# A change to a kernel

A Trainium2 kernel in raw Bass. Each change is traced through the code before it is run; then its result is given, and at the end why.

## The inputs

From the reference program:

~~~python
D_MODEL = 2048
BATCH = 1
SEQ = 256
DEPTH = 1
DEC_BATCH = 8
DEC_SEQ = 4
PAST_LEN = 2048
PAGE_SIZE = 128
N_MEM = 256
D_MIX = D_MODEL
D_A = D_MIX // 4
D_B = D_MIX // 4
D_C = D_MIX // 2
CONV_A_WIDTH = 31
S5_GROUP = 16
S5_GROUPS = D_B // S5_GROUP
S5_STATE = 64
SSD_HEAD_DIM = 64
SSD_HEADS = D_C // SSD_HEAD_DIM
SSD_GROUPS = 2
SSD_HPG = SSD_HEADS // SSD_GROUPS
SSD_STATE = 128
SSD_CONV_WIDTH = 4
SSD_CHUNK = 128
D_XBC = D_C + 2 * SSD_GROUPS * SSD_STATE
D_IN = 2 * D_A + D_B + D_C + D_XBC + SSD_HEADS
IN_SPLITS = (D_A, 2 * D_A, 2 * D_A + D_B, 2 * D_A + D_B + D_C, 2 * D_A + D_B + D_C + D_XBC)
XA_HEADS = 4
XA_HEAD_DIM = D_MODEL // XA_HEADS
D_FF = 5504
FFN_CONV_WIDTH = 3
EPS = 1e-6
kernel_name = "hymba_style_conv_s5_ssd_hybrid_step"
~~~

The reference program's inputs, by name, type and shape:

~~~text
x_prompt: float32 [1, 256, 2048]
x_sample: float32 [8, 4, 2048]
mem_prompt: float32 [1, 256, 2048]
cache_mem_k: float32 [1, 8, 256, 4, 512]
cache_mem_v: float32 [1, 8, 256, 4, 512]
state_conv_a: float32 [1, 8, 30, 512]
state_s5_re: float32 [1, 8, 32, 64]
state_s5_im: float32 [1, 8, 32, 64]
state_conv_c: float32 [1, 8, 3, 1536]
state_ssd: float32 [1, 8, 16, 64, 128]
state_ffn_conv: float32 [1, 8, 2, 5504]
norm_mix_w: float32 [1, 2048]
w_in: float32 [1, 2048, 4112]
conv_a_w: float32 [1, 31, 512]
conv_a_b: float32 [1, 512]
ln_a_w: float32 [1, 512]
ln_a_b: float32 [1, 512]
s5_lam_re: float32 [1, 32, 64]
s5_lam_im: float32 [1, 32, 64]
s5_log_dt: float32 [1, 32]
s5_b_re: float32 [1, 32, 64, 16]
s5_b_im: float32 [1, 32, 64, 16]
s5_c_re: float32 [1, 32, 16, 64]
s5_c_im: float32 [1, 32, 16, 64]
s5_d: float32 [1, 512]
s5_glu_w: float32 [1, 512, 512]
s5_glu_b: float32 [1, 512]
conv_c_w: float32 [1, 4, 1536]
conv_c_b: float32 [1, 1536]
ssd_dt_bias: float32 [1, 16]
ssd_a_log: float32 [1, 16]
ssd_d: float32 [1, 16]
ssd_norm_w: float32 [1, 1024]
w_out: float32 [1, 2048, 2048]
norm_xa_w: float32 [1, 2048]
norm_mem_w: float32 [1, 2048]
xa_wq: float32 [1, 2048, 2048]
xa_wk: float32 [1, 2048, 2048]
xa_wv: float32 [1, 2048, 2048]
xa_wo: float32 [1, 2048, 2048]
norm_ffn_w: float32 [1, 2048]
ffn_w_gate: float32 [1, 2048, 5504]
ffn_w_up: float32 [1, 2048, 5504]
ffn_conv_w: float32 [1, 3, 5504]
ffn_conv_b: float32 [1, 5504]
ffn_w_down: float32 [1, 5504, 2048]
final_norm_w: float32 [2048]
~~~

## The kernel

This version passes the check below. Parts that the changes do not touch are left out, as marked.

~~~python
import math
from contextlib import ExitStack
import concourse.bass as bass
from concourse import mybir
F32 = mybir.dt.float32
F32R = mybir.dt.float32r
ALU = mybir.AluOpType
ACT = mybir.ActivationFunctionType
AX = mybir.AxisListType
P = 128
D = 2048
KT = D // P
NP, NB, NL = 256, 8, 4
NS = NB * NL
T = NP + NS
# ... lines 16 to 28 left out
NH, HP, NST = 16, 64, 128
YT = NH * HP // P
XH, XD = 4, 512
# ... lines 32 to 43 left out
SERIES = {
# ... lines 45 to 51 left out
    "dve_mixers": (("centred", 4), ("conf_read", 1), ("conf_scaled", 4), ("cat_a", 4), ("tok_read", 3),
# ... lines 53 to 60 left out
    before = 0
# ... lines 62 to 75 left out
def hymba_step(nc, I, O):
    ctx = ExitStack()
    sems = {}
    def S(name):
        name = PLACE.get(name, (name, 0))[0]
        if name not in sems:
            sems[name] = ctx.enter_context(nc.semaphore(name))
        return sems[name]
    def at(name, count):
        return S(name), count + PLACE.get(name, (name, 0))[1]
    def alloc(stack, name, shape, dt=F32):
        return stack.enter_context(nc.sbuf_tensor(name, shape, dt))
    with ctx:
        def sb(name, shape, dt=F32):
            return alloc(ctx, name, shape, dt)
        ident = sb("ident", [P, P])
        ones = sb("ones", [P, P])
# ... lines 93 to 98 stand in the diff
        segmask = sb("segmask", [NH, T])
        prm = sb("prm", [P, 120 + 104 + 124])
        lev = ExitStack()
        mlo = alloc(lev, "mlo", [P, KT, NM], F32R)
        lev.close()
        xT = sb("xT", [P, KT, T])
        x_spill = nc.dram_tensor("x_spill", [P, KT, T], F32, kind="Internal").ap()
        ssq = sb("ssq", [P, T])
        sqt = sb("sqt", [P, T])
        rstd = sb("rstd", [P, T])
        hbuf = sb("hbuf", [P, 2, T])
        lev = ExitStack()
        raw_lo = alloc(lev, "raw_lo", [P, 4, 1024], F32R)
        lev.close()
        raw = sb("raw", [P, 4, 1024])
        msum = sb("msum", [P, 6])
        xsum = sb("xsum", [P, 2, 3])
        pairs = sb("pairs", [P, 2])
        gcol_b = sb("gcol_b", [P, 4])
# ... lines 118 to 123 left out
        lev = ExitStack()
# ... lines 125 to 130 left out
        lev = ExitStack()
# ... lines 132 to 134 left out
        hhi = sb("hhi", [P, KT, T], F32R)
        hlo = sb("hlo", [P, KT, T], F32R)
        lev = ExitStack()
        xtok = alloc(lev, "xtok", [P, 3, D])
        lev.close()
        lev = ExitStack()
# ... lines 141 to 143 left out
        lev = ExitStack()
# ... lines 145 to 147 left out
        kT = sb("kT", [P, KT, NM])
        vtok = sb("vtok", [P, MT, D])
# ... lines 150 to 153 left out
        lev = ExitStack()
        hT = alloc(lev, "hT", [P, KT, T])
        lev.close()
        lev = ExitStack()
# ... lines 158 to 162 left out
        xc = alloc(mixers, "xc", [P, 12, T])
        wdt = alloc(mixers, "wdt", [P, KT, NH])
        dtr = alloc(mixers, "dtr", [NH, 3, T])
        tokT = alloc(mixers, "tokT", [P, 9, NH])
        diag = alloc(mixers, "diag", [NH, NH])
        hcol = alloc(mixers, "hcol", [NH, 4])
        R_DT, R_CS, R_END = [dtr[:, i, :] for i in range(3)]
        R_RAW, R_EXP, R_LN, R_W, R_T = [zs[0:NH, i, :] for i in (3, 4, 5, 6, 7)]
        lev = ExitStack()
        rows = alloc(lev, "rows", [P, 3, P])
# ... lines 173 to 180 left out
        lev = ExitStack()
# ... lines 182 to 198 left out
        lev = ExitStack()
        xdt = alloc(lev, "xdt", [P, 3, NH * HP])
        xds = alloc(lev, "xds", [P, NH * HP])
        btok = alloc(lev, "btok", [P, 3, 2, NST])
        cb = alloc(lev, "cb", [P, 2, 2, P])
        cbs = alloc(lev, "cbs", [NS, 2, NS])
        pvT = alloc(lev, "pvT", [P, NH * HP])
        ecl = alloc(lev, "ecl", [P, NH])
        dec = alloc(lev, "dec", [P, 2, NP])
        decs = alloc(lev, "decs", [NS, 2, NS])
        eb = alloc(lev, "eb", [P, P + NS])
# ... lines 210 to 216 stand in the diff
        qm = alloc(lev, "qm", [P, KT, NB, NS])
        lev.close()
        whi = sb("whi", [P, 2, 1024], F32R)
        wlo = sb("wlo", [P, 2, 1024], F32R)
        lev = ExitStack()
        over = ExitStack()
        osum = alloc(over, "osum", [P, XD])
        over.close()
# ... lines 225 to 235 left out
        lev = ExitStack()
# ... lines 237 to 241 left out
        lev = ExitStack()
# ... lines 243 to 253 left out
        lev = ExitStack()
# ... lines 255 to 265 left out
        def turned_p(t):
            flat = pTm[:, t, :, :].rearrange("p b x -> p (b x)")
            first = flat[:, 0:7 * (P + NL)].rearrange("p (b x) -> p b x", x=P + NL)[:, :, 0:P]
            src = B[6 + t][:, 0:P].rearrange("p (h b l) -> p b h l", h=XH, b=NB)
            return ((first.rearrange("p b (h c) -> p b h c", c=NS)[:, :, :, 0:NL], src[:, 0:7]),
                    (pTm[:, t, 7, :].rearrange("p (h c) -> p h c", c=NS)[:, :, NS - NL:NS], src[:, 7]))
        B = [ctx.enter_context(nc.psum_tensor(f"bank{i}", [P, 512], F32)) for i in range(8)]
        def v3(ap, n):
            return ap.rearrange("p (a b) -> p a b", b=n)
        def vsplit(ap, n):
            return ap.rearrange("p (a b) -> p a b", a=n)
        def up_sample(t):
            return v3(up[:, t, UP:UP + NB * US], US)
        def xb(t):
            return xbr_a[:, t, :] if t < 7 else xbr_b[:, t - 7, :]
        def xbr_sample(t):
            return v3(xb(t)[:, XP:XP + NB * XS], XS)
# ... lines 283 to 290 left out
        DG = 8
# ... lines 292 to 342 left out
        def _(sp):
# ... lines 344 to 346 left out
            def first_states():
# ... lines 348 to 350 left out
                def hist_load(dst, src):
                    sp.dma_start(dst, src).then_inc(S("hist_loaded"), 16)
# ... lines 353 to 448 left out
            for half in range(2):
                c0 = half * DG * P
                def down(f, j):
                    sp.wait_ge(*at("w_lo", NB_DOWN + half * FT + f - 3))
                    slot = (NB_DOWN + half * FT + j) % 4
                    src = wd[f, :, c0:c0 + DG * P] if isinstance(f, int) \
                        else wd[bass.ds(f, 1), :, c0:c0 + DG * P].rearrange("a p n -> p (a n)")
                    sp.dma_start(raw[:, slot, :], src).then_inc(S(f"raw_loaded{slot}"), 16)
# ... lines 457 to 462 left out
            for n in range(4):
                for t in range(3):
# ... lines 465 to 469 left out
                    dst = O["y_prompt"][0, t * P:(t + 1) * P, n * 512:(n + 1) * 512] if t < 2 \
                        else O["y_sample"].rearrange("b l d -> (b l) d")[:, n * 512:(n + 1) * 512]
                    sp.dma_start(dst, yst[0:w, 3 * (n % 2) + t, :]).then_inc(S(f"st_y{n % 2}"), 16)
# ... lines 473 to 475 left out
        def _(pool):
            me = Own(pool, S("pool_step"))
            me.step(pool.memset(ident[:, :], 0.0))
# ... lines 479 to 481 left out
            me.step(pool.memset(bmask[:, :], 1.0))
# ... lines 483 to 485 left out
            me.step(pool.affine_select(out=ident[:, :], in_=ident[:, :], compare_op=ALU.not_equal, fill=1.0,
# ... lines 487 to 489 left out
            vneg = v3(negs[:, :], NL)
# ... lines 491 to 509 left out
                    me.link(pool.tensor_tensor(sqt[:, :], xT[:, k, :], xT[:, k, :], ALU.mult))
                    q = pool.tensor_tensor(ssq[:, :], ssq[:, :], sqt[:, :], ALU.add)
                    if k == tiles - 1:
                        q.then_inc(S("ssq_done"), 1)
                    else:
                        me.link(q)
            for h in range(XH):
                rows_h = bmask[NS * h:NS * (h + 1), :]
                me.link(pool.affine_select(out=rows_h, in_=rows_h, compare_op=ALU.is_ge, fill=0.0,
# ... lines 519 to 524 stand in the diff
                if j >= 1:
                    pool.wait_ge(*at("s5_h", 2 * j))
                pool.tensor_tensor(hAB[:, 0, :, :], g_, tabC[:, j, :].unsqueeze(1).to_broadcast([P, 2, NP]),
                                   ALU.mult).then_inc(S("s5_prod"), 1)
                pool.tensor_tensor(hAB[:, 1, :, :], g_, tabS[:, j, :].unsqueeze(1).to_broadcast([P, 2, NP]),
                                   ALU.mult).then_inc(S("s5_prod"), 1)
            pool.wait_ge(*at("s5_hs", 1))
            for i in range(2):
                last = hsr[:, i, :, :].rearrange("p j (b l) -> p b j l", l=NL)[:, :, :, NL - 1]
                pool.tensor_copy(s0s[:, i, :].rearrange("p (b j) -> p b j", j=SJ), last).then_inc(S("s5_fin"), 1)
            me.link(pool.memset(sqt[:, :], 0.0))
            for j in range(YT):
                g = j // 4
                for h in range(2):
                    pool.wait_ge(*at("decay", 4 * j + 2 * h + 1))
                    pool.tensor_tensor(vsplit(dec[:, h, :], 2), vsplit(dec[:, h, :], 2),
                                       cb[:, :, g, :], ALU.mult).then_inc(S("mixed"), 1)
                    pool.wait_ge(*at("decay", 4 * j + 2 * h + 2))
                    pool.tensor_tensor(decs[:, h, :], decs[:, h, :], cbs[:, g, :], ALU.mult)\
                        .then_inc(S("mixed"), 1)
# ... lines 545 to 547 left out
                pool.tensor_tensor(s0[:, j % 2, :, :], s0[:, j % 2, :, :],
                                   last.unsqueeze(2).to_broadcast([P, NB, NST]), ALU.mult)\
                    .then_inc(S("s0_decayed"), 1)
            for j in range(YT):
                pool.wait_ge(*at("gated", j + 1))
                dst = ssq if j < 4 else sqt
                me.link(pool.tensor_tensor(hbuf[:, 1, :], zs[:, j, :], zs[:, j, :], ALU.mult))
                q = pool.tensor_tensor(dst[:, :], dst[:, :], hbuf[:, 1, :], ALU.add)
# ... lines 556 to 585 left out
        def _(pe):
            def mm(out, l, r, start=True, stop=True):
                return pe.matmul(out, lhsT=l, rhs=r, start=start, stop=stop)
            pe.wait_ge(*at("consts", 1))
            pe.wait_ge(*at("x_loaded", 48))
            for k in range(KT):
                bk = B[4 + k % 3]
                if k >= 3:
                    pe.wait_ge(*at("s0_turned", k - 2))
                for t in range(2):
                    pe.transpose(bk[:, t * P:(t + 1) * P], xtok[:, t, k * P:(k + 1) * P], ident[:, :])
                if k == KT - 1:
                    pe.wait_ge(*at("mix_loaded", 16))
                    pe.transpose(B[0][:, 0:KT], rows[0:KT, 0, :], ident[0:KT, 0:KT])
                pe.transpose(bk[:, NP:T], xtok[0:NS, 2, k * P:(k + 1) * P], ident[0:NS, 0:NS]).then_inc(S("s0_t"), 1)
            pe.wait_ge(*at("norm_r", 2))
            for t in range(3):
                w = P if t < 2 else NS
                q = mm(B[7][:, t * P:t * P + w], xsum[0:w, 1, t:t + 1].to_broadcast([w, P]), ident[0:w, 0:w])
            q.then_inc(S("sum_mm"), 1)
            def in_group(g, hook):
                for s in range(8):
# ... lines 608 to 610 left out
                    for m in range(GM):
                        if s == 0 and g > 0:
                            pe.wait_ge(*at("in_read", 4 * (g - 1) + m + 1))
                        for kk in range(2):
                            if g == 0 and m == 0:
                                pe.wait_ge(*at("hmix", 2 * s + kk + 1))
                            q = mm(B[m][:, 0:T], w[:, kk, m * P:(m + 1) * P], hT[:, 2 * s + kk, :],
# ... lines 618 to 626 left out
            def s5_in(j):
# ... lines 628 to 631 left out
                for i in range(2):
                    l, r = s5_lhs(i, j)
                    q = pe.matmul(B[4 + j % 2][:, i * NP:(i + 1) * NP], lhsT=l, rhs=uT[r:r + 32, j // 4, 0:NP],
                                  start=True, stop=True, tile_position=(r, 0))
                q.then_inc(S("s5_in"), 1)
            def s5_out(j):
                jt, r = j // 4, 32 * (j % 4)
                bk = B[6 + jt % 2]
# ... lines 640 to 644 left out
                for i in range(2):
                    pe.wait_ge(*at("s5_h", 2 * j + i + 1))
                    q = pe.matmul(bk[r:r + 32, 0:NP], lhsT=cT[:, i, jt, r:r + 32], rhs=hri[:, j % 2, i, :],
                                  start=i == 0, stop=i == 1, tile_position=(0, r))
                q.then_inc(S("s5_h_used"), 1)
                for i in range(2):
                    q = pe.matmul(bk[r:r + 32, NP:T], lhsT=cT[:, i, jt, r:r + 32], rhs=hsr[:, i, j, :],
                                  start=i == 0, stop=i == 1, tile_position=(0, r))
                if j % 4 == 3:
                    q.then_inc(S("s5_y"), 1)
            def conf_sum(name, src, bk):
                for t in range(4):
                    pe.wait_ge(*at(name, t + 1))
                    q = mm(B[bk][:, 0:T], ones[:, :], src[:, t, :], t == 0, t == 3)
                q.then_inc(S("conf_mm"), 1)
            def export(r):
# ... lines 661 to 665 left out
                if r == 4:
                    pe.wait_ge(*at("s5_fin", 2))
                    for i in range(2):
                        pe.transpose(B[4][0:SJ, i * P:(i + 1) * P], fin[:, i, :], ident[:, :])
                    for i in range(2):
                        q = pe.transpose(B[5][:, i * P:(i + 1) * P], s0s[:, i, :], ident[:, :])
                else:
                    for t in range(4):
                        if r == 0:
                            pe.transpose(B[4][0:HA, t * P:(t + 1) * P], up[:, t, UP - HA:UP], ident[:, :])
                        else:
                            pe.transpose(B[4][0:HC, t * P:(t + 1) * P], xb(4 * (r - 1) + t)[:, XP - HC:XP],
                                         ident[:, :])
                    for t in range(4):
                        if r == 0:
                            q = pe.transpose(B[5][0:NS, t * P:(t + 1) * P], new_a[:, t * NS:(t + 1) * NS],
                                             ident[:, :])
                        else:
                            c0 = (4 * (r - 1) + t) * NB * HC
                            q = pe.transpose(B[5][0:NB * HC, t * P:(t + 1) * P], new_c[:, c0:c0 + NB * HC],
                                             ident[:, :])
                q.then_inc(S("ex_mm"), 1)
            def glu(m):
                if m == 0:
                    pe.wait_ge(*at("glu_loaded", 16))
                bk = B[4 + m % 2]
                if m >= 2:
                    pe.wait_ge(*at("s5_gate", m - 1))
                for k in range(4):
                    if m == 0:
                        pe.wait_ge(*at("s5_gelu", k + 1))
                    q = mm(bk[:, 0:T], glu_w[:, k, m * P:(m + 1) * P], uT[:, k, :], k == 0, k == 3)
                q.then_inc(S("glu_mm"), 1)
            def hook_in(x):
                if x == 1:
                    pe.wait_ge(*at("rows_loaded", 16 * 17))
                    pe.wait_ge(*at("rows_spread", 2))
                    pe.transpose(B[6][:, 0:120], rows[0:120, 0, :], ident[0:120, 0:120])
                    pe.transpose(B[6][:, 120:224], rows[0:104, 1, :], ident[0:104, 0:104])
                    pe.transpose(B[6][:, 224:348], rows[0:124, 2, :], ident[0:124, 0:124]).then_inc(S("s0_t"), 1)
                    pe.wait_ge(*at("wdt_loaded", 16))
                    for k in range(KT):
                        pe.wait_ge(*at("hmix", k + 1))
                        q = mm(B[7][0:NH, 0:T], wdt[:, k, :], hT[:, k, :], k == 0, k == KT - 1)
                    q.then_inc(S("dt_mm"), 1)
                if x == 2:
                    pe.wait_ge(*at("s0_turned", 17))
                    pe.wait_ge(*at("hist_loaded", 16 * 9))
                    for i in range(2):
                        q = pe.transpose(B[4][:, i * P:(i + 1) * P], srow[:, i, :], ident[:, :])
                    q.then_inc(S("s0_t"), 1)
                    for c in range(2):
                        for t in range(4):
                            q = pe.transpose(B[5 + c][:, t * 120:(t + 1) * 120], harow[:, c, t * P:(t + 1) * P],
                                             ident[0:120, 0:120])
                        q.then_inc(S("s0_t"), 1)
                if x == 4:
                    pe.wait_ge(*at("s0_turned", 18))
                    for t in range(12):
                        q = pe.transpose(B[4][:, t * 24:(t + 1) * 24], hcrow[:, t * P:(t + 1) * P],
                                         ident[0:24, 0:24])
                    q.then_inc(S("s0_t"), 1)
                if x == 7:
# ... lines 729 to 731 left out
                    for i in range(4):
                        for t in range(4):
                            src = bpad[:, i, 4 * t:4 * t + 4, :].rearrange("p a b -> p (a b)") if i < 2 \
                                else cpad[:, i - 2, t, :, :].rearrange("p a b -> p (a b)")
                            q = pe.transpose(B[4 + i][:, t * P:(t + 1) * P], src, ident[:, :])
                        q.then_inc(S("s0_t"), 1)
                if x == 10:
                    pe.wait_ge(*at("s0_turned", 25))
                    pe.wait_ge(*at("in_read", 4))
                    for r in range(4):
                        for i in range(2):
                            for jt in range(4):
                                l, row = s5_lhs(i, 4 * jt + r)
                                c0 = (4 * i + jt) * NS
                                q = pe.matmul(B[4 + r][:, c0:c0 + NS], lhsT=l, rhs=uT[row:row + 32, jt, NP:T],
                                              start=True, stop=True, tile_position=(row, 0))
# ... lines 748 to 766 left out
            def turn_mem(pair):
                if pair == 0:
                    pe.wait_ge(*at("memn", 2))
                    pe.wait_ge(*at("ex_read", 10))
                elif pair == 2:
                    pe.wait_ge(*at("conf_read", 1))
                elif pair >= 4:
                    pe.wait_ge(*at("m_lo", 2 * (pair - 1)))
                for k in (2 * pair, 2 * pair + 1):
                    for t in range(MT):
                        q = pe.transpose(mem_bank(pair)[:, (k % 2) * NM + t * P:(k % 2) * NM + (t + 1) * P],
                                         mtok[:, t, k * P:(k + 1) * P], ident[:, :])
# ... lines 779 to 796 stand in the diff
                    if c == 0:
                        pe.wait_ge(*at("in_read", 32))
# ... lines 799 to 811 stand in the diff
                    for g in range(2):
                        mm(B[6][:, (2 * c + g) * P:(2 * c + g + 1) * P], xc[:, 8 + g, c * P:(c + 1) * P],
                           xc[:, 10 + g, c * P:(c + 1) * P])
                for g in range(2):
                    q = mm(B[7][0:NS, g * NS:(g + 1) * NS], xc[:, 8 + g, NP:T], xc[:, 10 + g, NP:T])
                q.then_inc(S("cb_mm"), 1)
            def chunk_state(c):
                pe.wait_ge(*at("xds", c + 1))
                pe.wait_ge(*at("btok", 3))
                if c == 0:
                    pe.wait_ge(*at("xdt", 6))
                else:
                    pe.wait_ge(*at("st_read", 2))
                for g in range(2):
                    q = mm(B[2 + g][:, :], btok[:, c, g, :], xds[:, g * 512:(g + 1) * 512])
                q.then_inc(S("st_mm"), 1)
            def final_state():
                pe.wait_ge(*at("st_read", 4))
                for j in range(YT):
                    q = pe.transpose(B[2 + j // 4][:, (j % 4) * P:(j % 4 + 1) * P], xds[:, j * P:(j + 1) * P], ident[:, :])
                q.then_inc(S("st_mm"), 1)
            def kv_group(g, hook):
                for s in range(8):
# ... lines 835 to 838 left out
                    for t in range(MT):
# ... lines 840 to 843 left out
                        for kk in range(2):
# ... lines 845 to 848 left out
                            mm(B[t][:, :], xh, wh[:, kk, :], k == 0, False)
                            mm(B[t][:, :], xh, wl[:, kk, :], False, False)
                            q = mm(B[t][:, :], xl, wh[:, kk, :], False, k == KT - 1)
# ... lines 852 to 856 left out
            def k_turn(g):
                for i in range(2):
# ... lines 859 to 861 left out
                    for d in range(2):
                        for t in range(MT):
                            c0 = g * GW + (2 * i + d) * P
                            q = pe.transpose(B[6 + i][:, d * NM + t * P:d * NM + (t + 1) * P],
                                             vtok[:, t, c0:c0 + P], ident[:, :])
                    q.then_inc(S("k_t"), 1)
            def head_bcast(h, n=P):
                return ident[0:NH, h:h + 1].to_broadcast([NH, n])
            def ssd_a(j):
                for h in range(2):
# ... lines 872 to 875 left out
                    mm(B[2 + h][:, 0:T], head_bcast(2 * j + h), R_CS).then_inc(S("abc"), 1)
                if j > 0:
                    pe.wait_ge(*at("yo_read", j))
                else:
                    pe.wait_ge(*at("tok_read", 3))
                for h in range(2):
                    q = pe.matmul(B[4][HP * h:HP * (h + 1), 0:P + NS], lhsT=head_bcast(2 * j + h, HP),
                                  rhs=R_CS[:, P:T], start=True, stop=True, tile_position=(0, HP * h))
                q.then_inc(S("ebc"), 1)
                pe.wait_ge(*at(f"s0_loaded{j % 2}", 16 * (j // 2 + 1)))
                pe.wait_ge(*at("kT_read", (2, 4, 0, 6, 8)[j]) if j < 5 and j != 2 else at("upd_read", 2 * j))
                for b in range(NB):
                    q = pe.transpose(B[6 + b // 4][:, (b % 4) * P:(b % 4 + 1) * P], s0[:, j % 2, b, :], ident[:, :])
                    if b % 4 == 3:
                        q.then_inc(S("s0_t_mm"), 1)
            def ssd_b(j):
                g = j // 4
                if j > 0:
# ... lines 894 to 909 stand in the diff
                for b in range(NB):
                    q = mm(B[4][:, 384 + NL * b:384 + NL * (b + 1)], s0T[:, b, :],
# ... lines 912 to 920 stand in the diff
                    pe.wait_ge(*at("gate_sq", g + 1))
                    if g == 0:
                        pe.wait_ge(*at("seg", 48))
                    mm(B[2 + g][:, 0:T], ones[:, :], (ssq if g == 0 else sqt)[:, :]).then_inc(S("gate_mm"), 1)
            def hook_kv(y):
                if y < 4:
                    turn_mem(4 + y)
                if y == TOKENS_AT:
# ... lines 929 to 940 left out
                if j is not None:
                    if j == 0:
                        pe.wait_ge(*at("xds", 3))
# ... lines 944 to 982 left out
            def mean_square(n):
                def after(s):
                    if s == 4:
                        pe.wait_ge(*at("ssq_done", n))
                        mm(B[4][:, 0:T], ones[:, :], ssq[:, :]).then_inc(S("sum_mm"), 1)
# ... lines 988 to 997 left out
            def scores(n):
# ... lines 999 to 1001 left out
                for d in range(4):
                    q = mm(B[n % 2][:, 0:NM], qT[:, 4 * h + d, l * P:(l + 1) * P], kT[:, 4 * h + d, :],
                           d == 0, d == 3)
                q.then_inc(S("scores"), 1)
            def p_turn(n):
# ... lines 1007 to 1009 left out
                for t in range(MT):
                    c0 = (n % 2) * NM + t * P
                    q = pe.transpose(B[2][:, c0:c0 + P], pr[:, n % 2, t * P:(t + 1) * P], ident[:, :])
                q.then_inc(S("p_t"), 1)
            def p_values(n, part=range(4)):
# ... lines 1015 to 1018 left out
                for d in part:
                    for t in range(MT):
                        c0 = (4 * h + d) * P
                        q = mm(B[4][:, d * P:(d + 1) * P], vtok[:, t, c0:c0 + P], pT[:, n % 2, t, :],
# ... lines 1023 to 1025 left out
            def turn_k(q):
# ... lines 1027 to 1029 left out
                for i in range(2):
# ... lines 1031 to 1033 left out
                    for hh in range(2):
                        for t in range(MT):
                            c0 = (4 * (2 * i + hh) + d) * P
                            x = pe.transpose(B[5 + u % 3][:, hh * NM + t * P:hh * NM + (t + 1) * P],
                                             cache(b)[:, t, c0:c0 + P], ident[:, :])
                    x.then_inc(S("kc_t"), 1)
            def sample_scores(q):
# ... lines 1041 to 1045 left out
                for h in range(XH):
                    x = pe.matmul(B[3][NS * h:NS * (h + 1), 0:NM], lhsT=qm[:, 4 * h + d, b, :],
                                  rhs=kc[:, (2 * q + h // 2) % 4, h % 2, :], start=q == 0, stop=q == KQ - 1,
                                  tile_position=(0, NS * h))
                x.then_inc(S("s_scores"), 1)
            def sample_values(b):
                pe.wait_ge(*cache_loaded(NB + b))
                for t in range(MT):
                    for h in range(XH):
                        x = pe.matmul(B[3][NS * h:NS * (h + 1), 0:XD], lhsT=pTm[:, t, b, NS * h:NS * (h + 1)],
                                      rhs=cache(NB + b)[:, t, h * XD:(h + 1) * XD],
                                      start=b == 0 and t == 0, stop=b == NB - 1 and t == MT - 1,
                                      tile_position=(0, NS * h))
# ... lines 1059 to 1075 left out
            for n in range(N_IN_K, 8 + 1):
# ... lines 1077 to 1080 left out
                if n == N_IN_K:
                    pe.wait_ge(*at("ps_norm", 1))
                    for t in range(MT):
                        x = pe.transpose(B[6 + t][:, 0:P], prs[:, t * P:(t + 1) * P], ident[:, :])
# ... lines 1085 to 1094 left out
            for d in range(4):
                x = pe.transpose(B[5][:, d * P:(d + 1) * P], osum[:, d * P:(d + 1) * P], ident[:, :])
# ... lines 1097 to 1101 left out
            def ff_columns(s):
# ... lines 1103 to 1105 left out
                for i in range(2):
                    q = pe.transpose(B[5][:, i * 86:(i + 1) * 86], frow[:, i, :], ident[0:86, 0:86])
                q.then_inc(S("ff_t"), 1)
                for r in range(2):
                    lo, hi_ = (0, 32) if r == 0 else (32, FT)
                    for t in range(lo, hi_):
                        q = pe.transpose(B[6 + r][:, (t - lo) * 16:(t - lo + 1) * 16], fhrow[:, t * P:(t + 1) * P],
                                         ident[0:16, 0:16])
# ... lines 1114 to 1127 left out
            for r in range(11):
                if r >= 8:
                    pe.wait_ge(*at("fx_read", r - 7))
                for t in range(4 * r, min(4 * r + 4, FT)):
                    q = pe.transpose(B[r % 8][0:18, (t % 4) * P:(t % 4 + 1) * P], gcol[:, t, :], ident[:, :])
# ... lines 1133 to 1183 left out
        def _(sc_):
            a = sc_.activation
            me = Own(sc_, S("act_step"))
            def row_load(dst, src):
                sc_.dma_start(dst, src).then_inc(S("rows_loaded"), 16)
            def tiles(ap):
                return ap.rearrange("(k p) -> k p", p=P)
            sc_.dma_start(rows[0:16, 0, :], tiles(I["norm_mix_w"][0])).then_inc(S("mix_loaded"), 16)
# ... lines 1192 to 1213 left out
            sc_.dma_start(hcol[:, 0:1], I["ssd_a_log"][0].unsqueeze(1)).then_inc(S("hcol_loaded"), 16)
            sc_.dma_start(hcol[:, 1:2], I["ssd_dt_bias"][0].unsqueeze(1)).then_inc(S("hcol_loaded"), 16)
# ... lines 1216 to 1232 left out
            def in_evac(g):
                for m in range(GM):
                    sc_.wait_ge(*at("in_acc", 4 * g + m + 1))
                    bk = B[m]
# ... lines 1237 to 1259 left out
            def first_tap(dst, dst_s, src, src_s, w, b, name):
                a(dst, src, ACT.Identity, scale=w, bias=b).then_inc(S(name), 1)
# ... lines 1262 to 1336 left out
            for t in range(12):
                sc_.wait_ge(*at("conv_c_taps", t + 1))
                a(xc[:, t, :], xc[:, t, :], ACT.Silu).then_inc(S("conv_c"), 1)
# ... lines 1340 to 1345 left out
            def mem_hi(k):
                sc_.wait_ge(*at("mem_t", k // 2 + 1))
                bk = B[4 + k // 2 if k < 8 else 6 + (k // 2) % 2]
# ... lines 1349 to 1396 left out
            def ssd_decay(j):
# ... lines 1398 to 1400 left out
                for h in range(2):
                    sc_.wait_ge(*at("seg", 6 * j + 3 * h + 2))
                    a(dec[:, h, :], dec[:, h, :], ACT.Exp).then_inc(S("decay"), 1)
                    sc_.wait_ge(*at("seg", 6 * j + 3 * h + 3))
                    a(decs[:, h, :], decs[:, h, :], ACT.Exp).then_inc(S("decay"), 1)
            def ssd_states(j):
# ... lines 1407 to 1413 left out
                for i in range(2):
# ... lines 1415 to 1417 left out
                    a(s0T[:, 4 * i:4 * i + 4, :], v3(B[6 + i][:, :], P), ACT.Copy).then_inc(S("s0_T"), 1)
# ... lines 1419 to 1501 left out
            def p_copy(n):
# ... lines 1503 to 1505 left out
                a(pT[:, n % 2, :, :], v3(B[2][:, (n % 2) * NM:(n % 2 + 1) * NM], P), ACT.Copy).then_inc(S("pT"), 1)
            def o_hi(n):
                h, l = divmod(n, 2)
                sc_.wait_ge(*at("pv", n + 1))
                a(hhi[:, 4 * h:4 * h + 4, l * P:(l + 1) * P], v3(B[4][:, :], P), ACT.Copy).then_inc(S("o_hi"), 1)
# ... lines 1511 to 1517 left out
            for q in range(KQ + 2):
                if q < KQ:
# ... lines 1520 to 1522 left out
                    a(kc[:, (2 * q) % 4, :, :], v3(B[5 + (2 * q) % 3][:, :], NM), ACT.Copy).then_inc(S("kc_a"), 1)
# ... lines 1524 to 1532 left out
            for n in range(N_IN_K, 8 + 1):
# ... lines 1534 to 1540 left out
                if n == N_IN_K:
                    sc_.wait_ge(*at("pTm_zero", 1))
                    sc_.wait_ge(*at("ps_t", 1))
                    for dst, src in turned_p(0):
                        a(dst, src, ACT.Copy).then_inc(S("pTm_a"), 1)
# ... lines 1546 to 1651 left out
        def _(v):
# ... lines 1653 to 1764 left out
            ts(R_RAW, B[7][0:NH, 0:T], hcol[:, 1:2], None, ALU.add).then_inc(S("dt_read"), 1)
# ... lines 1766 to 1783 left out
            for c0, n, w in ((0, 2, P), (NP, NB, NL)):
                seg_ = R_CS[:, c0:c0 + n * w].rearrange("p (a b) -> p a b", b=w)
                q = tt(R_END[:, c0:c0 + n * w].rearrange("p (a b) -> p a b", b=w),
                       seg_[:, :, w - 1:w].to_broadcast([NH, n, w]), seg_, ALU.subtract)
# ... lines 1788 to 1791 left out
            v.tensor_scalar(diag[:, :], ident[0:NH, 0:NH], hcol[:, 3:4], None, ALU.mult).then_inc(S("dt_rows"), 1)
            turned(20, *[(xbr_sample(t)[:, :, 0:HC], v3(B[4][:, t * 24:(t + 1) * 24], HC)) for t in range(12)])
            for i in range(4):
                turned(21 + i, ((bT if i < 2 else cT)[:, i % 2, :, :], v3(B[4 + i][:, :], P)))
# ... lines 1796 to 1800 left out
            while n < NP:
                er, ei = sc[:, 16, :], sc[:, 17, :]
                step = min(n, 32)
                for o in range(0, n, step):
                    e_r = er.unsqueeze(2).to_broadcast([P, SJ, step])
                    e_i = ei.unsqueeze(2).to_broadcast([P, SJ, step])
# ... lines 1807 to 1835 left out
            a_r = sc[:, 12, :].unsqueeze(2).to_broadcast([P, SJ, NB])
            a_i = sc[:, 13, :].unsqueeze(2).to_broadcast([P, SJ, NB])
# ... lines 1838 to 1873 left out
            for j in range(SJ):
                v.wait_ge(*at("s5_in", j + 1))
                ps = v3(B[4 + j % 2][:, :], NP)
                tt(tAB[:, 0, :, :], ps, tabC[:, j, :].unsqueeze(1).to_broadcast([P, 2, NP]), ALU.mult)\
                    .then_inc(S("s5_turned"), 1)
                tt(tAB[:, 1, :, :], ps, tabS[:, j, :].unsqueeze(1).to_broadcast([P, 2, NP]), ALU.mult)\
# ... lines 1880 to 1887 left out
                mag = sc[:, 14, j:j + 1].to_broadcast([P, NP])
# ... lines 1889 to 1918 left out
            for t in range(4):
# ... lines 1920 to 1922 left out
                weights = prm[:, C_CAW + 4 + t:C_CAW + 4 * WA:4].unsqueeze(1).unsqueeze(1)\
                    .to_broadcast([P, NB, NL, HA])
# ... lines 1925 to 1951 left out
            def conv_c(t):
                v.wait_ge(*at("tap_c", 2 * t + 2))
                for w in range(1, WC):
                    wc = col(C_CCW + 12 * w + t)
                    me.step(stt(xc[:, t, 0:NP], xb(t)[:, w:w + NP], wc, xc[:, t, 0:NP], ALU.mult, ALU.add))
                    vs = vsplit(xc[:, t, NP:T], NB)
# ... lines 1958 to 1980 left out
            def mem_lo(k):
                v.wait_ge(*at("m_hi", k - k % 2 + 2))
                bk = B[4 + k // 2 if k < 8 else 6 + (k // 2) % 2]
                stt(mlo[:, k, :], bk[:, (k % 2) * NM:(k % 2 + 1) * NM], col(C_MEM + k), mhi[:, k, :].bitcast(F32),
# ... lines 1985 to 1993 left out
            for k in range(2, 8):
                mem_lo(k)
            def per_head(q, c, w, h0=0, n=NH):
                return tokT[0:w, 3 * q + c, h0:h0 + n].unsqueeze(2).to_broadcast([w, n, HP])
            def token_columns():
                v.wait_ge(*at("st_s5", 64))
                v.wait_ge(*at("st_conv_a", 32))
                v.wait_ge(*at("st_conv_c", 96))
# ... lines 2002 to 2013 stand in the diff
                       per_head(0, c, w, 8 * hf, 8), ALU.mult).then_inc(S("xdt"), 1)
                v.wait_ge(*at("b_t", c + 1))
                v.tensor_copy(btok[0:w, c, :, :], v3(B[5][0:w, 0:2 * P], P)).then_inc(S("btok"), 1)
                if c == 2:
                    v.wait_ge(*at("xdt", 6))
                    tt(v3(xds[:, :], HP), v3(xdt[:, 0, :], HP), per_head(2, 0, P), ALU.mult).then_inc(S("xds"), 1)
            def chunk_state(c):
                v.wait_ge(*at("st_mm", c + 1))
                if c == 0:
                    for g in range(2):
                        v.tensor_copy(pvT[:, g * 512:(g + 1) * 512], B[2 + g][:, :]).then_inc(S("st_read"), 1)
                    tt(v3(xds[:, :], HP), v3(xdt[:, 1, :], HP), per_head(2, 1, P), ALU.mult).then_inc(S("xds"), 1)
                else:
                    v.wait_ge(*at("st_read", 2))
                    me.link(tt(v3(xds[:, :], HP), v3(pvT[:, :], HP), ecl[:, :].unsqueeze(2).to_broadcast([P, NH, HP]),
                               ALU.mult))
                    for g in range(2):
                        part = xds[:, g * 512:(g + 1) * 512]
                        tt(part, B[2 + g][:, :], part, ALU.add).then_inc(S("st_read"), 1)
            def final_state():
                v.wait_ge(*at("st_mm", 3))
# ... lines 2035 to 2042 stand in the diff
                    .then_inc(S("cb_read"), 1)
# ... lines 2044 to 2051 stand in the diff
                    v.wait_ge(*at("abc", hd + 1))
                    if j > 0:
                        v.wait_ge(*at("y_mm", 2 * (j - 1) + h + 1))
                    for c in range(2):
                        stt(dec[:, h, c * P:(c + 1) * P], B[2 + h][:, c * P:(c + 1) * P],
                            tokT[:, 3 + c, hd:hd + 1], negmask[:, :], ALU.subtract, ALU.add).then_inc(S("seg"), 1)
                    stt(decs[:, h, :], B[2 + h][0:NS, NP:T], tokT[0:NS, 5, hd:hd + 1], negs[:, :],
                        ALU.subtract, ALU.add).then_inc(S("seg"), 1)
            def ssd_b(j):
                v.wait_ge(*at("yo_mm", j + 1))
                tt(yo[:, :], B[4][:, 256:256 + P + NS], eb[:, :], ALU.mult).then_inc(S("yo_read"), 1)
                me.link(stt(hbuf[:, 0, :], xc[:, j, :], col(C_SSDD + j), B[5][:, 0:T], ALU.mult, ALU.add))
# ... lines 2064 to 2066 left out
            def ssd_update(j):
                v.wait_ge(*at("upd_mm", j + 1))
                v.wait_ge(*at("s0_decayed", j + 1))
                for i in range(2):
                    part = s0[:, j % 2, 4 * i:4 * i + 4, :]
                    tt(part, v3(B[6 + i][:, :], NST), part, ALU.add).then_inc(S("upd_read"), 1)
                if j == 3:
                    masked_b(1)
# ... lines 2075 to 2122 left out
            def split(g, s, width=GW):
                v.wait_ge(*at("w_hi", 8 * g + (s + 1)))
                wsl = slice(0, 2 * width)
# ... lines 2126 to 2192 left out
            def row_max(src, n, name):
                me.link(v.reduce_max(sm[:, n, 0:1], src, axis=AX.X))
# ... lines 2195 to 2204 left out
            def o_lo(n):
                h, l = divmod(n, 2)
                v.wait_ge(*at("o_hi", n + 1))
                tt(hlo[:, 4 * h:4 * h + 4, l * P:(l + 1) * P], v3(B[4][:, :], P),
                   hhi[:, 4 * h:4 * h + 4, l * P:(l + 1) * P].bitcast(F32), ALU.subtract).then_inc(S("o_lo"), 1)
            v.memset(qm[:, 0:KT // 2, :, :], 0.0).then_inc(S("qm_zero_v"), 1)
            for q in range(KQ + 2):
                if q < KQ:
# ... lines 2213 to 2216 left out
                    v.tensor_copy(kc[:, u % 4, :, :], v3(B[5 + u % 3][:, :], NM)).then_inc(S("kc_v"), 1)
# ... lines 2218 to 2226 left out
            for n in range(N_IN_K, 8 + 1):
# ... lines 2228 to 2237 left out
                if n == N_IN_K:
                    v.wait_ge(*at("pTm_zero", 1))
                    v.wait_ge(*at("ps_t", 1))
                    for dst, src in turned_p(1):
                        v.tensor_copy(dst, src).then_inc(S("pTm_v"), 1)
# ... lines 2243 to 2254 left out
            def ffn_columns():
                v.wait_ge(*at("ff_t", 1))
                v.tensor_copy(fprm[:, :, :], v3(B[5][:, 0:4 * FT], FT)).then_inc(S("ff_cols"), 1)
# ... lines 2258 to 2272 left out
            def taps(i, m):
# ... lines 2274 to 2291 left out
                v.tensor_copy(v3(gc[:, 2:18], 2), spad[:, m, :, NL:NL + 2]).then_inc(S("taps"), 1)
# ... lines 2293 to 2324 left out
            def add_half(hf):
                v.wait_ge(*at("d_slab", (hf + 1) * FT))
# ... lines 2327 to 2390 left out
~~~

## The check

Each version is built for the chip and then run in the instruction-level simulator with its race detector on. The run must end, and the outputs must be finite and agree with the reference within bounds. A version can fail by a data race, a semaphore race, a deadlock, NaN or inf, wrong values, a read of memory that it has not written, or a refusal by the build. The simulator fills memory that was never written with NaN and refuses most reads of bytes that still belong to an earlier tile.

## Change 1, to the kernel above

~~~diff
--- before.py
+++ after.py
@@ -93,6 +93,7 @@
         negmask = sb("negmask", [P, P])
         negs = sb("negs", [NS, NS])
         bmask = sb("bmask", [P, NB])
+        bsel = sb("bsel", [P, 2])
         g4 = sb("g4", [P, 4])
         gsel = sb("gsel", [P, 2])
         gneg = sb("gneg", [P, 2])
@@ -210,7 +211,7 @@
         yo = alloc(lev, "yo", [P, P + NS])
         s0 = alloc(lev, "s0", [P, 2, NB, NST])
         s0T = alloc(lev, "s0T", [P, NB, P])
-        bm = alloc(lev, "bm", [NS, NB, NST])
+        bm = alloc(lev, "bm", [P, 2, NST])
         lev.close()
         mixers.close()
         lev = ExitStack()
@@ -519,6 +520,8 @@
                                            base=0, pattern=[[-NL, NB]], channel_multiplier=1))
                 me.link(pool.affine_select(out=rows_h, in_=rows_h, compare_op=ALU.is_ge, fill=0.0,
                                            base=NL - 1, pattern=[[NL, NB]], channel_multiplier=-1))
+                pool.tensor_copy(bsel[NS * h:NS * (h + 1), :], rows_h[:, 2 * h:2 * h + 2]).then_inc(S("bsel"), 1)
+                pool.wait_ge(*at("bsel", h + 1))
             for j in range(SJ):
                 pool.wait_ge(*at("s5_scanned", j + 1))
                 g_ = gri[:, j % 2, :, :]
@@ -779,18 +782,25 @@
                 q.then_inc(S("mem_t"), 1)
             for pair in range(4):
                 turn_mem(pair)
+            def four_times(out, cols, unit):
+                for r in range(0, P, NS):
+                    q = pe.matmul(out[r:r + NS, :], lhsT=cols, rhs=unit, start=True, stop=True, tile_position=(0, r))
+                return q
             def token_columns():
                 pe.wait_ge(*at("dt_rows", 1))
                 pe.wait_ge(*at("ex_read", 10))
                 for q3 in range(3):
-                    for c in range(3):
-                        w = P if c < 2 else NS
-                        q = pe.transpose(B[4][0:w, (q3 * 3 + c) * NH:(q3 * 3 + c + 1) * NH],
-                                         dtr[:, q3, c * P:c * P + w], ident[0:NH, 0:NH])
+                    for c in range(2):
+                        pe.transpose(B[4][:, (q3 * 3 + c) * NH:(q3 * 3 + c + 1) * NH],
+                                     dtr[:, q3, c * P:(c + 1) * P], ident[0:NH, 0:NH])
+                    four_times(B[4][:, (q3 * 3 + 2) * NH:(q3 * 3 + 3) * NH], dtr[:, q3, NP:T], ident[0:NH, 0:NH])
                 q = mm(B[4][:, 256:256 + NH], ones[0:NH, :], diag[:, :])
                 q.then_inc(S("tok_mm"), 1)
+            def turn_tokens(out, tile, c):
+                if c < 2:
+                    return pe.transpose(out, tile[:, c * P:(c + 1) * P], ident[:, :])
+                return four_times(out, tile[:, NP:T], ident[:, :])
             def token_rows(c):
-                w = P if c < 2 else NS
                 pe.wait_ge(*at("conv_c", 12))
                 for hf in range(2):
                     bk = B[2 + hf]
@@ -799,13 +809,13 @@
                     else:
                         pe.wait_ge(*at("xdt", 2 * (c - 1) + hf + 1))
                     for t in range(4):
-                        q = pe.transpose(bk[0:w, t * P:(t + 1) * P], xc[:, 4 * hf + t, c * P:c * P + w], ident[:, :])
+                        q = turn_tokens(bk[:, t * P:(t + 1) * P], xc[:, 4 * hf + t, :], c)
                     q.then_inc(S("x_t"), 1)
                 bk = B[5]
                 if c > 0:
                     pe.wait_ge(*at("btok", c))
                 for g in range(2):
-                    q = pe.transpose(bk[0:w, g * P:(g + 1) * P], xc[:, 8 + g, c * P:c * P + w], ident[:, :])
+                    q = turn_tokens(bk[:, g * P:(g + 1) * P], xc[:, 8 + g, :], c)
                 q.then_inc(S("b_t"), 1)
             def c_b():
                 for c in range(2):
@@ -894,16 +904,18 @@
                     pe.wait_ge(*at("gated", j))
                 else:
                     pe.wait_ge(*at("btok", 3))
-                for h in range(2):
-                    hd = 2 * j + h
-                    r = HP * h
-                    pe.wait_ge(*at("mixed", 4 * j + 2 * h + 2))
-                    for c in range(2):
-                        pe.matmul(B[5][r:r + HP, c * P:(c + 1) * P], lhsT=xdt[:, c, hd * HP:(hd + 1) * HP],
-                                  rhs=dec[:, h, c * P:(c + 1) * P], start=True, stop=True, tile_position=(0, r))
-                    q = pe.matmul(B[5][r:r + HP, NP:T], lhsT=xdt[0:NS, 2, hd * HP:(hd + 1) * HP],
-                                  rhs=decs[:, h, :], start=True, stop=True, tile_position=(0, r))
-                    q.then_inc(S("y_mm"), 1)
+                pe.wait_ge(*at("mixed", 4 * j + 4))
+                for c in range(3):
+                    for h in range(2):
+                        hd = 2 * j + h
+                        r = HP * h
+                        if c < 2:
+                            pe.matmul(B[5][r:r + HP, c * P:(c + 1) * P], lhsT=xdt[:, c, hd * HP:(hd + 1) * HP],
+                                      rhs=dec[:, h, c * P:(c + 1) * P], start=True, stop=True, tile_position=(0, r))
+                        else:
+                            pe.matmul(B[5][r:r + HP, NP:T], lhsT=xdt[0:NS, 2, hd * HP:(hd + 1) * HP],
+                                      rhs=decs[:, h, :], start=True, stop=True, tile_position=(0, r))\
+                                .then_inc(S("y_mm"), 1)
                 pe.wait_ge(*at("eb_ready", j + 1))
                 pe.wait_ge(*at("s0_T", 2 * j + 2))
                 mm(B[4][:, 256:256 + P], pvT[:, j * P:(j + 1) * P], xc[:, 10 + g, P:NP])
@@ -912,9 +924,12 @@
                            xc[:, 10 + g, NP + NL * b:NP + NL * (b + 1)])
                 q.then_inc(S("yo_mm"), 1)
                 pe.wait_ge(*at("masked_b", g + 1))
-                for i in range(2):
-                    q = mm(B[6 + i][:, :], xds[0:NS, j * P:(j + 1) * P],
-                           bm[:, 4 * i:4 * i + 4, :].rearrange("p b n -> p (b n)"))
+                for r in range(4):
+                    rows = slice(NS * r, NS * (r + 1))
+                    q = pe.matmul(B[6 + r // 2][:, (r % 2) * 2 * NST:(r % 2 + 1) * 2 * NST],
+                                  lhsT=xds[rows, j * P:(j + 1) * P],
+                                  rhs=bm[rows, :, :].rearrange("p b n -> p (b n)"),
+                                  start=True, stop=True, tile_position=(NS * r, 0))
                 q.then_inc(S("upd_mm"), 1)
             def gate_sums():
                 for g in range(2):
@@ -2002,12 +2017,11 @@
                 v.wait_ge(*at("tok_mm", 1))
                 src = B[4][:, 0:9 * NH].rearrange("p (q c h) -> p q c h", q=3, c=3)
                 dst = tokT[:, :, :].rearrange("p (q c) h -> p q c h", q=3)
-                v.tensor_copy(dst[:, :, 0:2, :], src[:, :, 0:2, :]).then_inc(S("tok_read"), 1)
-                v.tensor_copy(dst[0:NS, :, 2, :], src[0:NS, :, 2, :]).then_inc(S("tok_read"), 1)
+                v.tensor_copy(dst, src).then_inc(S("tok_read"), 2)
                 v.tensor_copy(ecl[:, :], B[4][:, 256:256 + NH]).then_inc(S("tok_read"), 1)
                 v.wait_ge(*at("tok_read", 3))
             def token_rows(c):
-                w = P if c < 2 else NS
+                w = P
                 for hf in range(2):
                     v.wait_ge(*at("x_t", 2 * c + hf + 1))
                     tt(v3(xdt[0:w, c, hf * 512:(hf + 1) * 512], HP), v3(B[2 + hf][0:w, :], HP),
@@ -2035,8 +2049,8 @@
                 me.step(v.tensor_copy(s0T[:, 0:4, :], v3(B[2][:, :], P)))
                 v.tensor_copy(s0T[:, 4:8, :], v3(B[3][:, :], P)).then_inc(S("st_out"), 1)
             def masked_b(g):
-                tt(bm[:, :, :], btok[0:NS, 2, g, :].unsqueeze(1).to_broadcast([NS, NB, NST]),
-                   bmask[0:NS, :].unsqueeze(2).to_broadcast([NS, NB, NST]), ALU.mult).then_inc(S("masked_b"), 1)
+                tt(bm[:, :, :], btok[:, 2, g, :].unsqueeze(1).to_broadcast([P, 2, NST]),
+                   bsel[:, :].unsqueeze(2).to_broadcast([P, 2, NST]), ALU.mult).then_inc(S("masked_b"), 1)
             def c_b():
                 v.wait_ge(*at("cb_mm", 1))
                 v.tensor_copy(cb[:, :, :, :], B[6][:, :].rearrange("p (c g n) -> p c g n", c=2, g=2))\
@@ -2044,8 +2058,9 @@
                 v.tensor_copy(cbs[:, :, :], v3(B[7][0:NS, 0:2 * NS], NS)).then_inc(S("cb_read"), 1)
             def sample_tokens():
                 v.wait_ge(*at("btok", 3))
+                v.wait_ge(*at("bsel", 4))
                 masked_b(0)
-                tt(v3(xds[0:NS, :], HP), v3(xdt[0:NS, 2, :], HP), per_head(2, 2, NS), ALU.mult).then_inc(S("xds"), 1)
+                tt(v3(xds[:, :], HP), v3(xdt[:, 2, :], HP), per_head(2, 2, P), ALU.mult).then_inc(S("xds"), 1)
             def ssd_a(j):
                 for h in range(2):
                     hd = 2 * j + h
~~~

### Trace

1. The hunks in order.
- SBUF: new `bsel` [128, 2].
- `bm` goes from [32, 8, 128] to [128, 2, 128], which is smaller per partition.
- Pool: copy from `bmask` into `bsel` per quadrant, new semaphore `bsel`, counts 1 to 4.
- PE `token_columns`: new `four_times`; sample columns of `B[4]` are written by four column-tile matmuls. New `turn_tokens`.
- PE `token_rows`: for c = 2, `B[2]`, `B[3]`, `B[5]` are filled on 128 partitions.
- PE `ssd_b`: one wait `mixed` 4j+4; loops swapped; `y_mm` moves to the c = 2 matmuls.
- PE update: four row-tile matmuls into `B[6]`, `B[7]`.
- DVE `token_columns`: one copy with `tok_read` +2; `token_rows` has `w = P`.
- DVE `masked_b`: 128 partitions, reads `bsel`.
- DVE `sample_tokens`: waits `bsel` 4; `xds` written on 128 partitions.

2. `bsel` on Pool. Are the operands in range and ordered? h = 0: partitions 0..31, `bmask` columns 0:2. h = 2: partitions 64..95, columns 4:6. h = 3: partitions 96..127, columns 6:8 of NB = 8, in range. The copy follows two `me.link(pool.affine_select(...))` on the same `rows_h`; the class `Own` is left out, so what `link` waits for is not visible. Elsewhere `me.link(tensor_tensor(sqt...))` is followed by a direct read of `sqt`, which suggests a completion wait. `pool.wait_ge(*at("bsel", h + 1))` keeps one increment in flight, so each count has one meaning. The first reader, `masked_b(0)`, sits behind `v.wait_ge(*at("bsel", 4))`. Is there a cycle? Pool reaches this loop before `s5_scanned`, and its only new wait is on its own copy. DVE waits one way only.

3. Mask meaning. With `channel_multiplier=1`, `pattern=[[-NL, NB]]` and a slice per quadrant, `bmask[p, b]` is 1 where the token in the quadrant lies in 4b..4b+3. So `bsel[32r + i, k]` picks batch 2r + k. This fits the column use in step 8.

4. `four_times`. r = 0, 32, 64, 96: `out[r:r+32]`, `tile_position=(0, r)`; the column position equals the output start partition, as the Trainium skill, TensorE: Matmul & The Clock Gate, requires. For `dtr`: `lhsT` [16, 32] (columns 256:288), `rhs` `ident[0:16, 0:16]`, output [32, 16] at columns 32:48, 80:96, 128:144 for q3 = 0, 1, 2. For `xc`: `lhsT` [128, 32], `rhs` [128, 128], output [32, 128]. Both start at partition 0. Every matmul has `start=True, stop=True`, which clears bits, not data, and nothing accumulates. A product with the identity is the transpose provided the inputs are finite; the printed lines give no non-finite `dtr` or `xc`. These are column tiles on disjoint partitions, in one row group. The increments `tok_mm`, `x_t`, `b_t` sit on the last matmul, and matmuls complete in program order, so each covers the earlier ones.

5. DVE `token_columns`. `src` is `B[4][:, 0:144]`. Written? c = 0, 1 by transposes on 128 partitions, c = 2 now on all four quadrants: all 144 columns on 128 partitions. `tok_read` gives 2, then 3; the total stays 3, matching `("tok_read", 3)` in `SERIES`. The printed waits, `pe.wait_ge(*at("tok_read", 3))` and `v.wait_ge(*at("tok_read", 3))`, are on the full count. Waits in omitted lines are not visible.

6. DVE `token_rows(2)` with `w = P`. Reads `B[2+hf][0:128]` after `x_t` 5, 6 and `B[5][0:128, 0:256]` after `b_t` 3; step 4 shows these written. It writes `xdt[:, 2]` and `btok[:, 2]`, both allocated with 128 partitions. Do the new partitions 32..127 still belong to an earlier tile? The same tensors are written on 128 partitions for c = 0, 1, behind `st_s5`, `st_conv_a`, `st_conv_c`. PE overwrites of `B[2+hf]` at c = 2 wait `xdt` 3, 4, and of `B[5]` wait `btok` 2; those readers covered 128 partitions already. In `sample_tokens`, `xds[32:128]` is newly written; its last readers (`final_state` transposes) read all partitions at once, so whichever wait guarded rows 0..31 guards these. The call order is left out.

7. `ssd_b` reorder. Pool increments `mixed` four times per j: j = 0 reaches 4, j = 3 reaches 16, j = 7 reaches 32. The wait 4j+4 equals the old last wait. Does the later `y_mm` close a cycle? `mixed` 4j+4 needs `decay` 4j+4, which needs `seg` 6j+6, which DVE `ssd_a(j)` gives after `y_mm` 2(j−1)+2 = 2j, from `ssd_b(j−1)`. No dependence on `y_mm` of the same j. Is `dec[:, h]` overwritten early? Order is (c0,h0), (c0,h1), (c1,h0), (c1,h1), (c2,h0) giving 2j+1, (c2,h1) giving 2j+2. DVE's `y_mm` 2(j−1)+h+1 still follows every PE read of `dec[:, h]` and `decs[:, h]`. This hunk holds.

8. The update matmuls, operands. r = 0: partitions 0..31, `B[6][:, 0:256]`. r = 1: partitions 32..63, `B[6][:, 256:512]`. r = 2: 64..95, `B[7][:, 0:256]`. r = 3: 96..127, `B[7][:, 256:512]`. `lhsT` [32, 128], `rhs` [32, 256], the row position equals the start partition. `B[6+i]` holds batches 4i..4i+3, as `ssd_update` reads with `v3(B[6 + i][:, :], NST)`. The arithmetic is right.

9. The update matmuls, banks. Can two of them write one bank at once? r = 0 has `tile_position=(0, 0)` and r = 1 has `(32, 0)`; both write `B[6]`, partitions 0..127, so all four quadrants. No wait lies between them: only the last `q` carries `upd_mm`. The TensorE page says matmuls in distinct row groups run concurrently, a few ns apart. The Trainium skill, PSUM — Partial Sum Buffer, says different row tiles may not access one bank at the same time, that software must synchronise them, that disjoint columns do not separate accesses, and that such writes raise the collision error at four or more fp32 columns; here there are 256. Program order of completion does not keep them from overlapping. The passing code avoids this: at `x == 10` each row r writes its own `B[4 + r]`. The pairs (0, 1) in `B[6]` and (2, 3) in `B[7]` conflict at j = 0 and at every j to 7.

10. `masked_b(1)` at j = 3 follows `upd_mm` 4, which covers all four reads of `bm`. Both SBUF inputs of `masked_b` start at partition 0. Space shrinks in `lev` and grows by one tiny tile.

11. Weighing. Steps 2 to 8 close on printed lines, apart from omitted waits. The conflict of step 9 is unsynchronised on every schedule and is first met in `ssd_b(0)`, at the matmul r = 1 into `B[6]`. A refusal by the build for the same pair ranks lower, since each operand is legal alone. The forecast is a PSUM bank conflict reported as a data race.

Verdict before the run: it fails with a data race (chance of passing: 14 in 100).

### Result

The version failed with a data race.

~~~text
PsumBankConflict: PSUM bank conflict (core 0): PE WRITE(bank6) and the earlier PE WRITE(bank6) both use PSUM bank 6, partitions 0-31, and nothing orders them: the earlier instruction is PE instruction #1166 and engine PE is only synchronized with PE instructions through #1126. PSUM collision: two Tensor Engine matmuls from different row tiles (stationary operands at SBUF partitions 0 and 32, tiling mode 32x128) write the same PSUM bank quadrant (partitions 0-127 and 0-127) without ordering. The PE array runs different row tiles of one tiling mode concurrently; on trn2 this is NRT error 1004 (PSUM_COLLISION) at 4 or more fp32 columns per matmul and silently wrong sums at 1-2 columns.
Prior Instruction I-2969 :  PE Matmult wait:S[masked_b]>=1 out=[dt.float32@bank6_set:[[512, 128], [1, 256]]] in=[dt.float32@bm_set:[[256, 32], [1, 256]], dt.float32@xds_set:[[1024, 32], [1, 128]]] start_tensor_calc=True stop_tensor_calc=True tile_size=(32, 128) tile_position=(0, 0) 
Current Instruction I-2970 :  PE Matmult out=[dt.float32@bank6_set+256:[[512, 128], [1, 256]]] in=[dt.float32@bm_set+8192:[[256, 32], [1, 256]], dt.float32@xds_set+32768:[[1024, 32], [1, 128]]] start_tensor_calc=True stop_tensor_calc=True tile_size=(32, 128) tile_position=(32, 0) 
~~~

## Trying a fix

Step 9 found it: the message's pair, stationary operands at partitions 0 and 32 writing bank6, is r = 0 and r = 1 at `masked_b` 1. A repair can complete r = 0 and r = 2 before r = 1 and r = 3, counted on an existing semaphore, since no further one can be allocated.

~~~diff
--- before.py
+++ after.py
@@ -925,5 +925,7 @@
                 q.then_inc(S("yo_mm"), 1)
                 pe.wait_ge(*at("masked_b", g + 1))
-                for r in range(4):
+                for r in (0, 2, 1, 3):
+                    if r == 1:
+                        pe.wait_ge(*at("bsel", 4 + 2 * (j + 1)))
                     rows = slice(NS * r, NS * (r + 1))
                     q = pe.matmul(B[6 + r // 2][:, (r % 2) * 2 * NST:(r % 2 + 1) * 2 * NST],
@@ -931,4 +933,6 @@
                                   rhs=bm[rows, :, :].rearrange("p b n -> p (b n)"),
                                   start=True, stop=True, tile_position=(NS * r, 0))
+                    if r % 2 == 0:
+                        q.then_inc(S("bsel"), 1)
                 q.then_inc(S("upd_mm"), 1)
             def gate_sums():
~~~

The tiles r = 0 and r = 2 use different banks, and PE waits for both before r = 1 and r = 3. `bsel` stands at 4 from Pool, and PE brings it to 4 + 2(j + 1). PE's increments follow `masked_b` 1, which follows DVE's wait for `bsel` 4, so they come after all four Pool increments and disturb no earlier wait. Two engines on one semaphore and a fault hidden so far are the remaining risks. Chance of passing: 86 in 100.

The patched version passed the check.

The passing run confirms that the wait on `bsel` separates r = 0 from r = 1 and r = 2 from r = 3, and that PE and Pool may share that semaphore in this order; it was not run on a chip. It cures the fault and keeps the four row tiles. That no further semaphore "can be allocated" rests on no printed line.

## Why change 1 failed

The Trainium skill, PSUM — Partial Sum Buffer, gives the deciding rule: different row tiles may not write one bank × quadrant at once, and software must order them. Queue order does not do that. Before the change, both update matmuls read `xds[0:NS, ...]`, a single row tile, and each had its own bank.

A chip would be harmed: the message and that page give error 1004 from four fp32 columns up, and these matmuls write 256.

The trace in hindsight. One phrase of step 4 is false: "in one row group" fits the `dtr` matmuls (16 rows), but the `xc` matmuls contract over 128 rows, which is all four 32-row groups. They are still a single row tile at row position 0, so the conclusion of that step stands. Step 9 decided the case, building on the bank and column map of step 8, and both hold. The message's operand offsets confirm step 11's placement at r = 1 in `ssd_b(0)`, and the build did not refuse the pair. The failing run stopped there, so it did not reach the pair in `B[7]` or the later j; the patched version orders both pairs at every j and passed. Several steps rested on left-out lines: step 2 (`Own.link`), step 5 (omitted `tok_read` waits), step 6 (the call order) and step 9's comparison with `x == 10`, where `row` comes from `s5_lhs`.

To carry over. When a change splits a matmul into row tiles with different `tile_position` rows, list the bank and output partitions of each tile. Two row tiles of one tiling mode that write one bank × quadrant need separate banks, or a wait or an explicit drain between them, even at disjoint columns.
